# A change to a kernel

A Trainium2 kernel in raw Bass. Each change is traced through the code before it is run; then its result is given, and at the end why.

## The inputs

From the reference program:

~~~python
D_MODEL = 1024
BATCH = 1
SEQ = 512
DEPTH = 1
GRID_W = 64
CTX_LEN = 256
N_MIXERS = 4
D_FF = 4 * D_MODEL
N_MOD = 6
EPS = 1e-6
CONV_W = 3
HG_HEAD_DIM = 128
HG_HEADS = D_MODEL // HG_HEAD_DIM
HG_CHUNK = 32
S5_GROUP = 16
S5_GROUPS = D_MODEL // S5_GROUP
S5_STATE = 64
S5_DT_MIN = 1e-3
S5_DT_MAX = 1e-1
NA_HEADS = 16
NA_HEAD_DIM = D_MODEL // NA_HEADS
NA_ROWS = 8
NA_COLS = 16
NA_STRIP = 2 * NA_COLS
DEPTH_2 = 2
N_ATTN_HEADS = 8
HEAD_DIM = D_MODEL // 16
ATTN_DIM = N_ATTN_HEADS * HEAD_DIM
Q_BLOCK = 128
FORGET_BIAS_MEAN = 3.0
POOL_WINDOWS = (2, 4, 8, 16)
N_POOL_GROUPS = len(POOL_WINDOWS)
POOL_GROUP_DIM = D_MODEL // 8
POOL_DIM = N_POOL_GROUPS * POOL_GROUP_DIM
EVEN_IN_DIM = 3 * ATTN_DIM + N_ATTN_HEADS + POOL_DIM
EVEN_MIX_DIM = ATTN_DIM + POOL_DIM
CONV_DIM = D_MODEL
CONV_WIDTH = 31
D_FF_2 = 2816
FFN_CONV_WIDTH = 3
N_EVEN = (DEPTH_2 + 1) // 2
N_ODD = DEPTH_2 // 2
_drawn_inputs = setup_inputs
def setup_inputs(seed=0):
    out = dict(first_inputs(seed))
    for name, value in second_inputs(seed + 1).items():
        if name != "x":
            out[name + "_2"] = value
    return out
def setup_inputs(seed=0):
    import zlib
    import numpy as np
    out = dict(_drawn_inputs(seed))
    spreads = {}
    factors = {'norm_gains': 3.136,
     'even_q_norm_g_2': 6.268,
     'even_k_norm_g_2': 4.957,
     'odd_dw_b_2': 3.386,
     'odd_ln_b_2': 6.951,
     'ffn_conv_b_2': 3.341,
     'odd_norm_g_2': 3.405,
     'odd_ln_g_2': 3.218}
    for name, (base, spread) in spreads.items():
        noise = np.random.default_rng([zlib.crc32(name.encode()), seed]).standard_normal(out[name].shape)
        drawn = base * np.exp(spread * noise) if base else spread * noise
        out[name] = jnp.asarray(drawn.astype(out[name].dtype))
    for name, factor in factors.items():
        out[name] = (out[name] * factor).astype(out[name].dtype)
    return out
~~~

## The kernel

This version passes the check below. Parts that the changes do not touch are left out, as marked.

~~~python
from contextlib import ExitStack
import concourse.bass as bass
from concourse import mybir
F32 = mybir.dt.float32
F32R = mybir.dt.float32r
ALU = mybir.AluOpType
ACT = mybir.ActivationFunctionType
AX = mybir.AxisListType
ds = bass.ds
P = 128
T = 512
TB = T // P
D = 1024
DC = D // P
# ... lines 15 to 17 left out
HEADS, DH = 8, 64
# ... lines 19 to 22 left out
TAPS_PE = (0, 3, 4, 4, 4, 5, 9, 13)
TAPS_ADD = (10, 10, 10, 10, 10, 10, 9, 7)
TAPS_EARLY = 10
TAPS_DVE = tuple(TAPS - a - b for a, b in zip(TAPS_PE, TAPS_ADD))
# ... lines 27 to 29 left out
UW = 256
MASKED = 1e30
LN_EXP, SILU, SIGMOID = "natural_log_exp_and_others", "silu_and_others", "sigmoid_and_others"
U_SCIN, U_SCOUT, U_MLP = 0, 12, 16
U_EVEN = U_MLP + 32
U_EOUT = U_EVEN + 8
U_PW1 = U_EOUT + 4 + 34
# ... lines 37 to 40 left out
ROWS, TILE_ROWS = {}, []
for _names in ([("ada_b", 48), ("gains", 32), ("sc_conv", 24), ("c", 8)],
# ... lines 43 to 51 left out
    TILE_ROWS.append(_row)
VT = len(TILE_ROWS)
# ... lines 54 to 71 stand in the diff
EVEN_COLUMNS = (1544, 1800, 0, 512, 256, 768, 1024, 1280)
QK_TILES = (0, 1, 4, 5, 2, 3, 6, 7)
POOL_TILES = (0, 1, 4, 5)
S_BANKS, POOL_BANK = (0, 1, 2), 3
def program(nc, i, out):
    ctx = ExitStack()
    with ctx:
        base = (nc.sbuf_base + 63) // 64 * 64
        def at(name, kib, shape, dt=F32):
            return nc.alloc_sbuf_tensor_at(name, shape, dt, offset=base + int(kib * 1024))
        def sem(name):
            return ctx.enter_context(nc.semaphore(name))
        X = at("X", 0, [P, DC, T])
        XH = at("XH", 16, [P, DC, T], F32R)
        XL = at("XL", 32, [P, DC, T], F32R)
        OT = at("OT", 16, [P, TB, T])
# ... lines 88 to 93 stand in the diff
        RAW = at("RAW", 80, [P, 2, 8, UW])
        WH = at("WH", 96, [P, 2, 8, UW], F32R)
# ... lines 96 to 101 stand in the diff
        VCOL = at("VCOL", 145, [P, sum(TILE_ROWS)])
        MACC = at("MACC", 148.5, [P, 6 * D])
# ... lines 104 to 106 left out
        CV = at("CV", 148.5, [P, DC, T])
        ARAW = at("ARAW", 172.5, [P, 2, 8, UW])
        FRAW = at("FRAW", 172.5, [P, 8, P])
        FH = at("FH", 176.5, [P, 8, P], F32R)
        FL = at("FL", 180.5, [P, 8, P], F32R)
        DG = at("DG", 172.5, [P, 2, max(TAPS_PE), P])
# ... lines 113 to 119 left out
        PR = at("PR", 180.5, [P, 2, T])
        PT = at("PT", 188.5, [P, 2, T])
        TA = at("TA", 188.5, [P, 2, T])
        TF = at("TF", 192.5, [P, 2, T])
        POOLED = [at("POOLED0", 186.5, [P, T])] + [at(f"POOLED{g}", 192.5 + 2 * g, [P, T]) for g in (1, 2, 3)]
        CA = at("CA", 188.5, [8, 2, 256 + T])
        ZP = at("ZP", 196.5, [P, 2, 2 + T])
        R = at("R", 200.75, [P, T])
        SQ = at("SQ", 202.75, [P, T])
        IDENT = at("IDENT", 204.75, [P, P], F32R)
        ONES = at("ONES", 205.25, [P, P])
        BD = at("BD", 205.75, [P, P])
        MASK = at("MASK", 206.25, [P, P], F32R)
        small = at("small", 206.75, [P, 136])
        PS_ = ctx.enter_context(nc.psum_tensor("PSUM", [P, 8, T], F32))
        ST_BANK, COL_BANK = 4, 5
        TURN_BANKS, LAST_BANKS = (6, 7, 4, 5), (2, 3, 6, 7)
        TAP_BANKS, SUM_BANK, SQUARE_BANK = ((4, 5), (6, 7)), 4, 5
        def col(name, k=0, n=1):
            t, r = ROWS[name]
            return VCOL[:, ds(k + (TILE_COL[t] + r), n)] if not isinstance(k, int) else \
                VCOL[:, TILE_COL[t] + r + k:TILE_COL[t] + r + k + n]
        def sc_(k, n=1):
            return small[:, k:k + n]
# ... lines 144 to 157 stand in the diff
        s_sqp = sem("square_summed_by_pe")
        s_ss, s_ln, s_r = sem("channel_sum"), sem("ln_of_sum"), sem("rms_ready")
        sp_t, sp_y, sp_h = sem("split_scaled"), sem("split_shifted"), sem("split_hi")
# ... lines 161 to 163 left out
        c_z, c_t, c_y, c_g, c_h = (sem("gconv_" + x) for x in ("cv", "centre", "taps", "gated", "hi"))
# ... lines 165 to 183 left out
        n_c, n_t, n_a, n_h = (sem("ln_" + x) for x in ("centred", "scaled", "silu", "hi"))
        s_zero = sem("pads_cleared")
# ... lines 186 to 205 stand in the diff
                t, r = ROWS[name]
                sp.dma_start(VROW[r:r + n, t, :], ap).then_inc(s_vin if t else s_vin0, 16)
            def r128(ap):
                return ap.rearrange("(r p) -> r p", p=P)
            rows("c", r128(i["c"][0]), 8)
# ... lines 211 to 219 stand in the diff
            rows("ln_g", r128(i["odd_ln_g_2"][0]), 8)
            rows("ln_b", r128(i["odd_ln_b_2"][0]), 8)
            rows("ffn_norm", i["ffn_norm_g_2"].rearrange("g (r p) -> (g r) p", p=P), 16)
            rows("pool_scale", r128(i["even_pool_scale_2"][0]), 4)
            for name in ("q", "k"):
                t, r = ROWS[name + "_g"]
                for half in range(2):
                    sp.dma_start(VROW[r:r + 1, t, half * DH:half * DH + DH], i[f"even_{name}_norm_g_2"]
                                 ).then_inc(s_vin, 16)
# ... lines 229 to 231 left out
            for layer in range(2):
                for tap in range(3):
# ... lines 234 to 256 stand in the diff
                    for j in range(2):
                        load(it * 2 + (U_MLP + 8 * g + j), j, w_in, it * (2 * UW) + (g * D + j * UW))
                with sp.Fori(0, 2) as it:
# ... lines 260 to 276 left out
            def feed_forward(layer):
                up, down = wview("ffn_w_up_2", layer), wview("ffn_w_down_2", layer)
                u = U_FFN[layer]
                for first, steps, kn in GROUPS:
# ... lines 281 to 284 left out
                    with sp.Fori(0, 2) as it:
                        for j in range(2):
                            load(it * 2 + (u + j), j, down, it * (2 * UW) + j * UW, 2 * first, kn)
                    u += 4
            feed_forward(0)
# ... lines 290 to 296 stand in the diff
                for j in range(2):
                    load(it * 2 + (U_PW2 + j), j, pw2, it * (2 * UW) + j * UW)
            feed_forward(1)
            rows_out = out[0].rearrange("(b p) d -> p b d", p=P)
            for n in range(3):
                sp.wait_ge(s_yc, 2 * n + 4)
# ... lines 303 to 308 left out
        def _(pool):
# ... lines 310 to 377 left out
            add_scaled(7)
        @block.scalar
# ... lines 380 to 388 stand in the diff
                act.activation(WH[:, j, a:b, :], RAW[:, j, a:b, :], ACT.Copy).then_inc(s_hi, 1)
            def prep_late(u):
                hi_half(u, 1, 0)
                hi_half(u, 1, 1)
            def square(stat, m, src):
# ... lines 394 to 400 left out
                act.activation(TF[:, m % 2 if isinstance(m, int) else 0, :], src, ACT.Square).then_inc(s_sqr, 1)
            def m_at_least(m, n):
                return not isinstance(m, int) or m >= n
            def rms(stat, scale):
                act.wait_ge(s_ss, stat + 1)
# ... lines 406 to 418 stand in the diff
                    act.activation(XH[:, c, :], TA[:, c % 2, :], ACT.Copy, scale=col(gain, k + c)).then_inc(sp_h, 1)
            def split_unscaled(stat, c, gain, k):
                act.wait_ge(s_xu, 8 * stat + c + 1)
                act.activation(XH[:, c, :], X[:, c, :], ACT.Copy, scale=col(gain, k + c)).then_inc(sp_g, 1)
            act.wait_ge(s_ve, 1)
            act.activation(sc_(S_CS, 8), col("c", 0, 8), ACT.Silu).then_inc(s_cs, 1)
# ... lines 425 to 439 stand in the diff
                        n = 2 * step + c
# ... lines 441 to 447 stand in the diff
                        act.wait_ge(c_g, n + 1)
                        act.activation(HH[:, n, :], TA[:, c, :], ACT.Copy).then_inc(c_h, 1)
# ... lines 450 to 688 left out
            for n in range(3):
                for half in range(2):
                    turned_copy(2 * n + 2 + half, n)
        @block.vector
# ... lines 693 to 699 stand in the diff
                lo_half(u, 1, 0)
                lo_half(u, 1, 1)
            def clear_sum(stat):
                dve.memset(SQ[:, :], 0.0).then_inc(s_sqa, 1)
            def add_square(stat, m):
                dve.wait_ge(s_sqr, 8 * stat + m + 1)
                dve.wait_ge(s_sqa, 9 * summed_before(stat) + 1 + m)
                tt(SQ[:, :], SQ[:, :], TF[:, m % 2, :], ALU.add).then_inc(s_sqa, 1)
# ... lines 708 to 721 stand in the diff
                def scaled(c):
                    tt(TA[:, c % 2, :], X[:, c, :], R[:, :], ALU.mult).then_inc(sp_t, 1)
                scaled(0)
                scaled(1)
                for c in range(DC):
                    dve.wait_ge(sp_h, 8 * m + c + 1)
                    if gain is None:
                        tt(XL[:, c, :], TF[:, c % 2, :], XH[:, c, :].bitcast(F32), ALU.subtract).then_inc(s_x, 1)
                    else:
                        stt(XL[:, c, :], TA[:, c % 2, :], col(gain, k + c), XH[:, c, :].bitcast(F32), ALU.mult,
                            ALU.subtract).then_inc(s_x, 1)
                    if c + 2 < DC:
                        if gain is not None:
                            dve.wait_ge(s_x, (0, 8, 40)[m] + c + 1)
                        scaled(c + 2)
# ... lines 737 to 756 left out
            def residual_window(u, j, n, stat=None, dst=X, first=False, prep=True, gain=None, k=0):
                dve.wait_ge(s_mm, u + 1)
                for c in range(2):
                    d = dst[:, ds(n + c, 1), :] if not isinstance(n, int) else dst[:, n + c:n + c + 1, :]
                    src = PS_[:, 2 * j + c:2 * j + c + 1, :]
# ... lines 762 to 773 left out
                if prep and not (stat is not None and n == 6 and gain is None):
                    lo_half(u + 2, j, 0)
                    lo_half(u + 2, j, 1)
# ... lines 777 to 814 stand in the diff
                elif u % 3 == 1:
                    dve.wait_ge(s_ev, u)
                    for c in range(2):
                        tt(ZP[:, c, 1:T + 1], banks(j, c), TF[:, c, :], ALU.mult).then_inc(c_z, 1)
                    dve.wait_ge(c_z, 2 * step + 2)
                    dve.tensor_copy(sc_(S_DUMP), sc_(S_EPS)).then_inc(s_ev, 1)
                    for tap, off in ((0, 0), (2, 2)):
                        for c in range(2):
# ... lines 823 to 825 left out
                            else:
                                dve.wait_ge(c_y, 4 * step + c + 1)
                            stt(TA[:, c, :], ZP[:, c, off:off + T], col("sc_conv", 8 * tap + n), TA[:, c, :],
                                ALU.mult, ALU.add).then_inc(c_y, 1)
# ... lines 830 to 862 stand in the diff
                with dve.Fori(0, 2) as it:
                    for j in range(2):
                        u = it * 2 + (U_MLP + 8 * g + j)
                        dve.wait_ge(s_mm, u + 1)
# ... lines 867 to 1106 left out
            for b in range(TB):
                dve.wait_ge(s_yr, b + 1)
                tt(XROW[:, b, 3 * UW:D], PS_[:, LAST_BANKS[b], 0:UW], XROW[:, b, 3 * UW:D], ALU.add).then_inc(s_ya, 1)
# ... lines 1110 to 1120 stand in the diff
                    for c in range(2):
                        wh, wl = (w[:, j, k, c * P:c * P + P] for w in (WH, WL))
                        o = PS_[:, 2 * j + c, :]
                        pe.matmul(o, wh, mh[:, k, :], start=(k == 0), stop=False)
                        pe.matmul(o, wh, ml[:, k, :], start=False, stop=False)
                        mm = pe.matmul(o, wl, mh[:, k, :], start=False, stop=(k == kn - 1))
                mm.then_inc(s_mm, 1)
# ... lines 1128 to 1135 left out
            def keep_busy(n, bank=7):
                for _ in range(n):
                    pe.matmul(PS_[:, bank, :], IDENT[:, :].bitcast(F32), VCOL[:, 0:T], start=True, stop=True)
            def channel_sum(stat):
                pe.wait_ge(s_sqa, 9 * summed_before(stat) + 9)
                if stat:
                    pe.wait_ge(s_r, stat)
                pe.matmul(PS_[:, ST_BANK, :], ONES[:, :], SQ[:, :], start=True, stop=True).then_inc(s_ss, 1)
            def square_to_sum(stat, m):
                pe.wait_ge(s_sqr, 8 * stat + m + 1)
# ... lines 1146 to 1203 stand in the diff
            for g in range(4):
                x_units(U_MLP + 8 * g, 4, 8)
                h_units(U_MLP + 8 * g + 4, 4, 8 + 8 * g)
            keep_busy(2)
# ... lines 1208 to 1219 stand in the diff
                pe.matmul(o, FH[:, k, :], XL[:, k, :], start=False, stop=False)
                mm = pe.matmul(o, FL[:, k, :], XH[:, k, :], start=False, stop=(k == 7))
                if k == 7:
                    mm.then_inc(s_f, 1)
                for c in range(2):
                    wh, wl = (w[:, 0, k, c * P:c * P + P] for w in (WH, WL))
# ... lines 1226 to 1228 left out
                    mm = pe.matmul(o, wl, XH[:, k, :], start=False, stop=(k == 7))
# ... lines 1230 to 1234 left out
            for b in range(TB):
                mm = pe.matmul(PS_[:, ST_BANK, b:b + 1], R[0:1, b * P:b * P + P], ONES[0:1, 0:1], start=True, stop=True)
# ... lines 1237 to 1245 left out
                if p >= 3:
                    head_sums(2 * (p - 3))
# ... lines 1248 to 1254 stand in the diff
                        xh, xl = (x[:, k, b * P:b * P + P] for x in (XH, XL))
                        pe.matmul(o, xh, WH[:, j, k, :], start=(k == 0), stop=False)
                        pe.matmul(o, xl, WH[:, j, k, :], start=False, stop=False)
                        mm = pe.matmul(o, xh, WL[:, j, k, :], start=False, stop=(k == 7))
                mm.then_inc(s_mm, 1)
# ... lines 1260 to 1265 left out
            for s in range(4 * HEADS + 3):
# ... lines 1267 to 1287 left out
                if s >= 3:
# ... lines 1289 to 1292 left out
                    for b in range(k % 4 + 1):
                        mm = pe.matmul(PS_[:, 6 + k % 2, 0:DH], PT[:, k % 2, b * P:b * P + P],
# ... lines 1295 to 1302 left out
            def out_chunk(u, n):
                j = u % 2
                if n < 4:
                    k, xh, xl = 4 + n, HHP[:, POOL_TILES[n], :], HLP[:, POOL_TILES[n], :]
# ... lines 1307 to 1313 stand in the diff
                for c in range(2):
                    wh, wl = (w[:, j, k, c * P:c * P + P] for w in (WH, WL))
# ... lines 1316 to 1318 left out
                    mm = pe.matmul(o, wl, xh, start=False, stop=(n == 7))
# ... lines 1320 to 1331 left out
                for n in range(4, 8):
                    out_chunk(u, n)
# ... lines 1334 to 1339 stand in the diff
                    if first == 0:
                        product(u, 0, XH, XL, 8, s_x, 32 if layer == 0 else 56, (ST_F0, ST_F1)[layer])
                        product(u + 1, 1, XH, XL, 8, s_x, 32 if layer == 0 else 56)
                        x_units(u + 2, 2 * steps - 2, 32 if layer == 0 else 56)
# ... lines 1344 to 1351 stand in the diff
            def turned(nth, n):
                for half in range(2):
                    bank = TURN_BANKS[(nth + half) % 4]
                    for b in range(2):
                        for c in range(2):
                            tr = pe.transpose(PS_[:, bank, b * UW + c * P:b * UW + c * P + P],
                                              X[:, 2 * n + c, (2 * half + b) * P:(2 * half + b) * P + P], IDENT[:, :].bitcast(F32))
                    tr.then_inc(s_yt, 1)
# ... lines 1360 to 1367 stand in the diff
                pe.wait_ge(s_ev, u + 2)
# ... lines 1369 to 1375 stand in the diff
                        pe.wait_ge(s_yc, 4)
                        turned(6, 2)
# ... lines 1378 to 1380 left out
                    for k in range(kn):
# ... lines 1382 to 1384 left out
                        mm = pe.matmul(o, xh, WL[:, j, k, :], start=False, stop=(k == kn - 1))
# ... lines 1386 to 1390 left out
            def taps(n):
# ... lines 1392 to 1397 left out
                for k in range(TAPS_PE[n]):
                    pe.wait_ge(g_d, first + (k + 1))
                    tap = TAPS - TAPS_PE[n] + k
                    mm = pe.matmul(o, DG[:, n % 2, k, :], UPAD[:, n, tap:tap + T], start=(k == 0),
                                   stop=(n == 1 and k == TAPS_PE[n] - 1))
                if n >= 2:
                    mm = pe.matmul(o, MASK[:, :].bitcast(F32), CV[:, 0, :], start=False, stop=True)
                mm.then_inc(g_m, 1)
            def unit_with_taps(n):
                u, j = U_PW1 + n, n % 2
# ... lines 1408 to 1414 stand in the diff
                    for c in range(2):
                        wh, wl = (w[:, j, k, c * P:c * P + P] for w in (WH, WL))
# ... lines 1417 to 1419 left out
                        mm = pe.matmul(o, wl, XH[:, k, :], start=False, stop=(k == 7))
# ... lines 1421 to 1434 left out
            for n in range(POOL_SUMS + 1, DC):
                pe.wait_ge(g_x, n + 1)
                mm = pe.matmul(PS_[:, SUM_BANK, :], ONES[:, :], CV[:, n, :], start=False, stop=(n == DC - 1))
                if n == DC - 1:
                    mm.then_inc(n_1, 1)
                pe.wait_ge(n_q, n + 1)
                pe.matmul(PS_[:, SQUARE_BANK, :], ONES[:, :], TA[:, n % 2, :], start=False, stop=(n == DC - 1)
                          ).then_inc(n_s, 1)
# ... lines 1443 to 1449 stand in the diff
                        for j in units:
                            for c in range(2):
                                wh, wl = (w[:, j, k, c * P:c * P + P] for w in (WH, WL))
# ... lines 1453 to 1455 left out
                                mm = pe.matmul(o, wl, HH[:, k, :], start=False, stop=(k == 7))
# ... lines 1457 to 1482 left out
~~~

## The check

Each version is built for the chip and then run in the instruction-level simulator with its race detector on. The run must end, and the outputs must be finite and agree with the reference within bounds. A version can fail by a data race, a semaphore race, a deadlock, NaN or inf, wrong values, a read of memory that it has not written, or a refusal by the build. The simulator fills memory that was never written with NaN and refuses most reads of bytes that still belong to an earlier tile.

## Change 1, to the kernel above

~~~diff
--- before.py
+++ after.py
@@ -54,18 +54,20 @@
 TILE_COL = [sum(TILE_ROWS[:t]) for t in range(VT)]
 S_EPS, S_BF, S_CS, S_MOD, S_DUMP = 0, 1, 2, 10, 58
 S_MN, S_RS, S_RR = 112, 120, 128
-S_GS0, S_MG0, S_GS1, S_MG1, S_Q8, S_RT = 66, 74, 82, 90, 98, 100
+S_GS0, S_MG0, S_GS1, S_MG1, S_Q8, S_RT, S_B1 = 66, 74, 82, 90, 98, 100, 104
 ST_X0, ST_Y0, ST_X1, ST_Y1, ST_X2, ST_F0, ST_X3, ST_F1 = range(8)
-def summed(a):
-    return (a // 2 + 1, (a + 1) // 2) if a < 8 else (a - 3, 4)
-def window_mods(u):
-    first = 8 + u + (u + 2) // 3
-    return range(first, first + (2 if u % 3 == 0 else 1))
+FIRST = 3
+WINDOW_MODS = {2: (8,), 3: (9, 10), 4: (11,), 5: (12,), 6: (13, 14), 7: (15,), 8: (16,), 9: (17, 18), 10: (19,),
+               11: (20,), 12: (21,), 13: (22,), 14: (23,)}
+def halves(u, n):
+    return u * 2 + (n - 2 * FIRST)
+def pieces(i, u):
+    return FIRST * i + u + 1
 def scaled_tap(n, k):
     return sum(TAPS_ADD[:n]) + k
 def added_tap(n, k):
     return scaled_tap(n, k) - n - 1
-SUMMED_BY_PE = (ST_X1, ST_X2)
+SUMMED_BY_PE = (ST_X0, ST_X1, ST_X2)
 def summed_before(stat):
     return stat - sum(other < stat for other in SUMMED_BY_PE)
 ROOT_LATE = (ST_X2, ST_F0, ST_F1)
@@ -88,6 +90,9 @@
         HH = at("HH", 48, [P, 8, T], F32R)
         HL = at("HL", 64, [P, 8, T], F32R)
         VROW = at("VROW", 48, [P, VT, P])
+        RAW_3 = at("RAW_3", 56, [P, 8, UW])
+        WH_3 = at("WH_3", 64, [P, 8, UW], F32R)
+        WL_3 = at("WL_3", 72, [P, 8, UW], F32R)
         CR = at("CR", 48, [97, HEADS, T])
         UP = at("UP", 64, [P, 4, 16 + T])
         PA = at("PA", 72.5, [P, 2, 16 + T])
@@ -96,6 +101,7 @@
         WL = at("WL", 112, [P, 2, 8, UW], F32R)
         Y = at("Y", 128, [P, DC, T])
         XROW = at("XROW", 128, [P, TB, D])
+        ARAW_2 = at("ARAW_2", 128, [P, 2, 8, UW])
         QK = at("QK", 128, [P, 8, T])
         HHP = at("HHP", 128, [P, 8, T], F32R)
         UPAD = at("UPAD", 128, [P, DC, PADU + T])
@@ -144,14 +150,16 @@
         s_raw = [sem("unit_loaded_even"), sem("unit_loaded_odd")]
         s_gate = [sem("gate_columns_loaded_even"), sem("gate_columns_loaded_odd")]
         s_hi, s_lo = sem("half_unit_hi"), sem("half_unit_lo")
+        s_raw0, s_hi0, s_lo0 = sem("first_pieces_loaded"), sem("first_piece_hi"), sem("first_piece_lo")
         s_mm, s_ev = sem("unit_multiplied"), sem("unit_banks_emptied")
         s_x, s_h = sem("input_chunk_ready"), sem("hidden_chunk_ready")
         s_xin = sem("x_rows_loaded")
         s_vin0, s_vin, s_vin2 = sem("first_vectors_loaded"), sem("vectors_loaded"), sem("bf_loaded")
         s_const, s_const0 = sem("constants_ready"), sem("constants_cleared")
-        s_xt, s_xe, s_vt, s_ve = sem("x_turned"), sem("x_copied"), sem("vectors_turned"), sem("vectors_copied")
+        s_xt, s_vt, s_ve = sem("x_turned"), sem("vectors_turned"), sem("vectors_copied")
         s_cs, s_sm = sem("silu_c"), sem("small_vector_step")
         s_ar = [sem("mod_weights_even"), sem("mod_weights_odd")]
+        s_ar2 = [sem("mod_weights_2_scale"), sem("mod_weights_2_shift")]
         s_ad, s_as, s_ap = sem("mod_unit_summed"), sem("mod_step"), sem("mod_unit_multiplied")
         s_ac = sem("mod_columns")
         s_xu, s_sqr, s_sqa = sem("chunk_to_square"), sem("chunk_squared"), sem("square_sum_step")
@@ -186,20 +194,40 @@
         s_yt, s_out = sem("out_turned"), sem("out_stored")
         s_yc, s_yr, s_ya = sem("turned_columns_copied"), sem("last_rows_multiplied"), sem("last_rows_added")
         block = ctx.enter_context(nc.Block())
+        def first_unit(u, i):
+            k = slice(2 * i, 2 * i + 2)
+            if u < 2:
+                return RAW[:, u, k, :], WH[:, u, k, :], WL[:, u, k, :]
+            return RAW_3[:, k, :], WH_3[:, k, :], WL_3[:, k, :]
         def wview(name, layer=0):
             return i[name][layer].rearrange("(k p) n -> p k n", p=P)
         @block.sync
         def _(sp):
             def load(u, j, w, c0, k0=0, kn=8):
-                if not (isinstance(u, int) and u < 2):
-                    sp.wait_ge(s_lo, u * 2 - 2)
+                if isinstance(u, int) and u < FIRST + 2:
+                    sp.wait_ge(s_lo0, pieces(3, u % 2))
+                else:
+                    sp.wait_ge(s_lo, halves(u - 2, 2))
                 sp.dma_start(RAW[:, j, 0:kn, :], w[:, k0:k0 + kn, ds(c0, UW)]).then_inc(s_raw[j], 16)
             def load_mod(a):
-                if a in (3, 5, 7, 9):
-                    sp.wait_ge(s_ap, summed(a - 2)[1])
-                elif a >= 2:
-                    sp.wait_ge(s_ad, summed(a - 2)[0])
+                if a == 9:
+                    sp.wait_ge(s_ap, 3)
+                else:
+                    sp.wait_ge(s_ad, 3 if a == 8 else a - 5)
                 sp.dma_start(ARAW[:, a % 2], ada[:, :, a * UW:a * UW + UW]).then_inc(s_ar[a % 2], 16)
+            def load_first_mod(i, part):
+                a = (4 + i, i)[part]
+                if i == 1:
+                    sp.wait_ge(s_xt, DC)
+                elif i >= 2:
+                    sp.wait_ge((s_ad, s_ap)[part], i - 1)
+                dst, done = ((ARAW, s_ar), (ARAW_2, s_ar2))[i % 2]
+                sp.dma_start(dst[:, part], ada[:, :, a * UW:a * UW + UW]).then_inc(done[part], 16)
+            def load_first_pieces(i):
+                for u in range(FIRST):
+                    sp.dma_start(first_unit(u, i)[0], scin[:, 2 * i:2 * i + 2, order[u]:order[u] + UW]).then_inc(s_raw0, 16)
+            scin, scout = wview("sc_w_in"), wview("sc_w_out")
+            order = (D, 2 * D, 0)
             ada = wview("ada_w")
             x_rows = i["x"][0].rearrange("(b p) d -> p b d", p=P)
             def rows(name, ap, n):
@@ -211,9 +239,16 @@
             rows("ada_b", r128(i["ada_b"][0]), 48)
             rows("gains", i["norm_gains"][0].rearrange("g (r p) -> (g r) p", p=P), 32)
             rows("sc_conv", i["sc_conv"][0].rearrange("g (r p) -> (g r) p", p=P), 24)
-            load_mod(0)
-            load_mod(1)
+            load_first_mod(0, 0)
             sp.dma_start(XROW[:, :, :], x_rows).then_inc(s_xin, 16)
+            load_first_mod(0, 1)
+            load_first_pieces(0)
+            load_first_mod(1, 0)
+            load_first_mod(1, 1)
+            load_first_pieces(1)
+            load_first_mod(2, 0)
+            load_first_mod(2, 1)
+            load_first_pieces(2)
             rows("even_norm", r128(i["even_norm_g_2"][0]), 8)
             rows("odd_norm", r128(i["odd_norm_g_2"][0]), 8)
             rows("dw_b", r128(i["odd_dw_b_2"][0]), 8)
@@ -234,23 +269,20 @@
                     rows(f"fw{layer}{tap}", r128(i["ffn_conv_w_2"][layer, tap]), 2 * NG)
                 rows(f"fb{layer}", r128(i["ffn_conv_b_2"][layer]), 2 * NG)
             sp.dma_start(small[0:8, S_BF:S_BF + 1], i["even_b_f_2"].rearrange("a h -> h a")).then_inc(s_vin2, 16)
-            scin, scout = wview("sc_w_in"), wview("sc_w_out")
-            order = (D, 2 * D, 0)
-            load(0, 0, scin, order[0])
-            load(1, 1, scin, order[1])
-            for a in range(2, 8):
-                load_mod(a)
-            for u in range(2, 16):
+            load_first_mod(3, 0)
+            load_first_mod(3, 1)
+            load_first_pieces(3)
+            for u in range(FIRST, 16):
                 if u < 12:
                     load(u, u % 2, scin, order[u % 3] + u // 3 * UW)
                 else:
                     load(u, u % 2, scout, (u - 12) * UW)
-                if u < 4:
-                    load_mod(6 + u)
-                else:
-                    for a in window_mods(u - 4):
-                        if a + 2 < 24:
-                            load_mod(a + 2)
+                if u == FIRST + 1:
+                    load_mod(8)
+                    load_mod(9)
+                for a in WINDOW_MODS.get(u - 4, ()):
+                    load_mod(a + 2)
+            load_mod(23)
             w_in, w_out = wview("mlp_w_in"), wview("mlp_w_out")
             for g in range(4):
                 with sp.Fori(0, 2) as it:
@@ -290,7 +322,7 @@
             pw1, pw2 = wview("odd_w_pw1_2"), wview("odd_w_pw2_2")
             pw1 = pw1.rearrange("p k (h n) -> p k h n", h=2)
             for n in range(DC):
-                sp.wait_ge(s_lo, (U_PW1 + n) * 2 - 2)
+                sp.wait_ge(s_lo, halves(U_PW1 + n - 2, 2))
                 sp.dma_start(RAW[:, n % 2, :, 0:P], pw1[:, :, 0, n * P:n * P + P]).then_inc(s_raw[n % 2], 16)
                 sp.dma_start(RAW[:, n % 2, :, P:UW], pw1[:, :, 1, n * P:n * P + P]).then_inc(s_gate[n % 2], 16)
             with sp.Fori(0, 2) as it:
@@ -380,9 +412,8 @@
         def _(act):
             def hi_half(u, j, half, kn=8):
                 if half == 0:
-                    if not (isinstance(u, int) and u < 2):
-                        act.wait_ge(s_mm, u - 1)
-                    act.wait_ge(s_raw[j], (u - j) * 8 + 16)
+                    act.wait_ge(s_mm, u - 1)
+                    act.wait_ge(s_raw[j], u * 8 - (16, 8)[j])
                     if isinstance(u, int) and U_PW1 <= u < U_PW2:
                         act.wait_ge(s_gate[j], (u - U_PW1 - j) * 8 + 16)
                 a, b = (0, 4) if half == 0 else (4, kn)
@@ -406,13 +437,18 @@
                 act.activation(R[:, :], PS_[:, ST_BANK, :], ACT.Ln, bias=sc_(S_EPS), scale=scale).then_inc(s_ln, 1)
                 act.wait_ge(s_ln, stat + 1)
                 act.activation(R[:, :], R[:, :], ACT.Exp, scale=-0.5).then_inc(s_r, 1)
-            def split_shift(m, gs, sh):
-                for c in range(DC):
+            def split_shift(m, gs, sh, chunks=range(DC)):
+                for c in chunks:
                     act.wait_ge(sp_t, 8 * m + c + 1)
                     act.activation(TF[:, c % 2, :], TA[:, c % 2, :], ACT.Identity, scale=sc_(gs + c),
                                    bias=sc_(sh + c)).then_inc(sp_y, 1)
                     act.wait_ge(sp_y, 8 * m + c + 1)
                     act.activation(XH[:, c, :], TF[:, c % 2, :], ACT.Copy).then_inc(sp_h, 1)
+            def first_hi(i):
+                for u in range(FIRST):
+                    raw, hi, lo = first_unit(u, i)
+                    act.wait_ge(s_raw0, 16 * FIRST * (i + 1))
+                    act.activation(hi, raw, ACT.Copy).then_inc(s_hi0, 1)
             def split(m, gain, k):
                 for c in range(DC):
                     act.wait_ge(sp_t, 8 * m + c + 1)
@@ -425,15 +461,17 @@
             act.preload_act_table_set(LN_EXP)
             for c in range(DC):
                 square(ST_X0, c, X[:, c, :])
+            first_hi(0)
             act.wait_ge(s_const, 1)
             rms(ST_X0, 1.0 / D)
-            for u in range(2):
-                hi_half(u, u, 0)
-                hi_half(u, u, 1)
-            act.wait_ge(s_sm, 3)
-            split_shift(0, S_GS0, S_MOD)
+            for i in range(4):
+                act.wait_ge(s_sm, 3 * i + 4)
+                split_shift(0, S_GS0, S_MOD, (2 * i, 2 * i + 1))
+                if i < 3:
+                    first_hi(i + 1)
             for u in range(12):
-                hi_half(u + 2, u % 2, 0)
+                if u:
+                    hi_half(u + 2, u % 2, 0)
                 step = u // 3
                 if u % 3 == 1:
                     for c in range(2):
@@ -441,7 +479,10 @@
                         act.wait_ge(c_z, n + 1)
                         act.activation(TA[:, c, :], ZP[:, c, 1:T + 1], ACT.Copy, scale=col("sc_conv", 8 + n)
                                        ).then_inc(c_t, 1)
-                hi_half(u + 2, u % 2, 1)
+                if u:
+                    hi_half(u + 2, u % 2, 1)
+                if u == 2:
+                    act.wait_ge(s_vt, VT)
                 if u % 3 == 2:
                     for c in range(2):
                         n = 2 * step + c
@@ -693,7 +734,7 @@
         def _(dve):
             tt, stt = dve.tensor_tensor, dve.scalar_tensor_tensor
             def lo_half(u, j, half, kn=8):
-                dve.wait_ge(s_hi, u * 2 + (half + 1))
+                dve.wait_ge(s_hi, halves(u, half + 1))
                 a, b = (0, 4) if half == 0 else (4, kn)
                 tt(WL[:, j, a:b, :], RAW[:, j, a:b, :], WH[:, j, a:b, :].bitcast(F32), ALU.subtract).then_inc(s_lo, 1)
             def prep_late(u):
@@ -708,14 +749,21 @@
             def banks(j, c):
                 return PS_[:, 2 * j + c, :]
             def mod_unit(a):
-                dve.wait_ge(s_ar[a % 2], 16 * (a // 2 + 1))
+                i = a - 4
+                if i in (1, 3):
+                    src, landed, n = ARAW_2[:, 0], s_ar2[0], i // 2 + 1
+                elif i < 4:
+                    src, landed, n = ARAW[:, 0], s_ar[0], i // 2 + 1
+                else:
+                    src, landed, n = ARAW[:, a % 2], s_ar[a % 2], a // 2 - 1
+                dve.wait_ge(landed, 16 * n)
                 dst = MACC[:, a * UW:a * UW + UW]
                 for k in range(8):
-                    w, s = ARAW[:, a % 2, k, :], sc_(S_CS + k)
+                    w, s = src[:, k, :], sc_(S_CS + k)
                     if k == 0:
                         dve.tensor_scalar(dst, w, s, None, ALU.mult).then_inc(s_as, 1)
                         continue
-                    dve.wait_ge(s_as, 7 * (summed(a)[0] - 1) + k)
+                    dve.wait_ge(s_as, 7 * i + k)
                     stt(dst, w, s, dst, ALU.mult, ALU.add).then_inc(s_as if k < 7 else s_ad, 1)
             def split(m, gs=None, gain=None, k=0):
                 dve.wait_ge(s_r, (ST_X0, ST_X1, ST_X3)[m] + 1)
@@ -777,38 +825,53 @@
                 if stat is not None and gain is None:
                     add_square(stat, n)
                     add_square(stat, n + 1)
-            for t in range(VT):
+            def turned_vectors(t):
                 n = TILE_ROWS[t]
                 dve.wait_ge(s_vt, t + 1)
-                dve.tensor_copy(VCOL[:, TILE_COL[t]:TILE_COL[t] + n], PS_[:, 6 + t % 2, 0:n]).then_inc(s_ve, 1)
-                if t == 0:
-                    dve.wait_ge(s_const, 7)
-                    clear_sum(ST_X0)
-                    dve.wait_ge(s_cs, 1)
-                    mod_unit(0)
-                    for c in range(DC):
-                        dve.wait_ge(s_xt, c + 1)
-                        dve.tensor_copy(X[:, c, :], PS_[:, c % 4, :]).then_inc(s_xe, 1)
-                        dve.wait_ge(s_xe, c + 1)
-                        dve.tensor_copy(sc_(S_DUMP), sc_(S_EPS)).then_inc(s_xu, 1)
-                        if c >= 1:
-                            add_square(ST_X0, c - 1)
-                    add_square(ST_X0, DC - 1)
-            for a in (2, 4, 6):
-                mod_unit(a)
-            for u in range(2):
-                lo_half(u, u, 0)
-                lo_half(u, u, 1)
-            dve.wait_ge(s_ac, 1)
-            tt(sc_(S_MOD, 16), PS_[:, COL_BANK, 0:16], col("ada_b", 0, 16), ALU.add).then_inc(s_sm, 1)
-            dve.wait_ge(s_sm, 1)
+                dve.tensor_copy(VCOL[:, TILE_COL[t]:TILE_COL[t] + n], PS_[:, 4 + t % 2, 0:n]).then_inc(s_ve, 1)
+            def scaled_x(c):
+                tt(TA[:, c % 2, :], X[:, c, :], R[:, :], ALU.mult).then_inc(sp_t, 1)
+            def first_lo(i):
+                for u in range(FIRST):
+                    raw, hi, lo = first_unit(u, i)
+                    dve.wait_ge(s_hi0, pieces(i, u))
+                    tt(lo, raw, hi.bitcast(F32), ALU.subtract).then_inc(s_lo0, 1)
+            turned_vectors(0)
+            dve.wait_ge(s_const, 7)
+            dve.wait_ge(s_ve, 1)
+            dve.tensor_scalar(sc_(S_B1, 8), col("ada_b", 8, 8), 1.0, None, ALU.add).then_inc(s_sm, 1)
+            dve.wait_ge(s_cs, 1)
+            mod_unit(4)
+            for c in range(DC):
+                dve.wait_ge(s_xt, c + 1)
+                dve.tensor_copy(X[:, c, :], PS_[:, c % 4, :]).then_inc(s_xu, 1)
+            first_lo(0)
+            dve.wait_ge(s_r, ST_X0 + 1)
+            scaled_x(0)
+            scaled_x(1)
+            for i in range(4):
+                dve.wait_ge(s_ap, i + 1)
+                dve.wait_ge(s_ac, i + 1)
+                for n in (2 * i, 2 * i + 1):
+                    dve.tensor_scalar(sc_(S_GS0 + n), PS_[:, COL_BANK, 8 + n:9 + n], sc_(S_B1 + n), col("gains", n),
+                                      ALU.add, ALU.mult).then_inc(s_sm, 1)
+                tt(sc_(S_MOD + 2 * i, 2), PS_[:, COL_BANK, 2 * i:2 * i + 2], col("ada_b", 2 * i, 2), ALU.add).then_inc(s_sm, 1)
+                for c in (2 * i, 2 * i + 1):
+                    dve.wait_ge(sp_h, c + 1)
+                    tt(XL[:, c, :], TF[:, c % 2, :], XH[:, c, :].bitcast(F32), ALU.subtract).then_inc(s_x, 1)
+                if i < 3:
+                    scaled_x(2 * i + 2)
+                    scaled_x(2 * i + 3)
+                    mod_unit(5 + i)
+                    first_lo(i + 1)
+            for t in range(1, VT):
+                turned_vectors(t)
             dve.wait_ge(s_ve, VT)
-            stt(sc_(S_GS0, 8), sc_(S_MOD + 8, 8), 1.0, col("gains", 0, 8), ALU.add, ALU.mult).then_inc(s_sm, 1)
             dve.tensor_scalar(sc_(S_Q8), col("q_g"), -DH ** -0.5, None, ALU.mult).then_inc(s_sm, 1)
-            split(0)
             for u in range(12):
                 step, j = u // 3, u % 2
                 dve.wait_ge(s_mm, u + 1)
+                bank = 6 if u == 2 else 2 * j
                 if u % 3 == 0:
                     dve.tensor_copy(TF[:, 0, :], banks(j, 0))
                     dve.tensor_copy(TF[:, 1, :], banks(j, 1)).then_inc(s_ev, 1)
@@ -830,33 +893,36 @@
                 else:
                     for c in range(2):
                         dve.wait_ge(c_y, 4 * step + 3 + c)
-                        tt(TA[:, c, :], banks(j, c), TA[:, c, :], ALU.mult).then_inc(c_g, 1)
+                        tt(TA[:, c, :], PS_[:, bank + c, :], TA[:, c, :], ALU.mult).then_inc(c_g, 1)
                     dve.wait_ge(c_g, 2 * step + 2)
                     dve.tensor_copy(sc_(S_DUMP), sc_(S_EPS)).then_inc(s_ev, 1)
-                lo_half(u + 2, j, 0)
-                lo_half(u + 2, j, 1)
+                if u:
+                    lo_half(u + 2, j, 0)
+                    lo_half(u + 2, j, 1)
                 if u % 3 == 2:
                     for c in range(2):
                         n = 2 * step + c
                         dve.wait_ge(c_h, n + 1)
                         tt(HL[:, n, :], TA[:, c, :], HH[:, n, :].bitcast(F32), ALU.subtract).then_inc(s_h, 1)
-                for a in window_mods(u):
+                for a in WINDOW_MODS.get(u, ()):
                     mod_unit(a)
             clear_sum(ST_Y0)
             for u in range(12, 16):
                 residual_window(u, u % 2, 2 * (u - 12), ST_Y0, Y, first=True)
-            dve.wait_ge(s_ac, 2)
+                for a in WINDOW_MODS.get(u, ()):
+                    mod_unit(a)
+            dve.wait_ge(s_ac, 5)
             tt(sc_(S_MOD + 16, 8), PS_[:, COL_BANK, 16:24], col("ada_b", 16, 8), ALU.add).then_inc(s_sm, 1)
-            dve.wait_ge(s_sm, 4)
+            dve.wait_ge(s_sm, 15)
             tt(sc_(S_MG0, 8), sc_(S_MOD + 16, 8), col("gains", 8, 8), ALU.mult).then_inc(s_sm, 1)
-            dve.wait_ge(s_sm, 5)
+            dve.wait_ge(s_sm, 16)
             post_norm(ST_Y0, 0, S_MG0)
-            dve.wait_ge(s_ac, 3)
+            dve.wait_ge(s_ac, 6)
             tt(sc_(S_MOD + 24, 24), PS_[:, COL_BANK, 24:48], col("ada_b", 24, 24), ALU.add).then_inc(s_sm, 1)
-            dve.wait_ge(s_sm, 6)
+            dve.wait_ge(s_sm, 17)
             stt(sc_(S_GS1, 8), sc_(S_MOD + 32, 8), 1.0, col("gains", 16, 8), ALU.add, ALU.mult).then_inc(s_sm, 1)
             tt(sc_(S_MG1, 8), sc_(S_MOD + 40, 8), col("gains", 24, 8), ALU.mult).then_inc(s_sm, 1)
-            dve.wait_ge(s_sm, 8)
+            dve.wait_ge(s_sm, 19)
             split(1)
             prep_late(U_MLP + 1)
             for g in range(4):
@@ -1110,11 +1176,10 @@
         @block.tensor
         def _(pe):
             def product(u, j, mh, ml, kn=8, ready=None, base_=0, stat=None):
-                if not (isinstance(u, int) and u < 2):
-                    pe.wait_ge(s_ev, u - 1)
+                pe.wait_ge(s_ev, u - 1)
                 for k in range(kn):
                     if k == 0 or k == 4:
-                        pe.wait_ge(s_lo, u * 2 + (k // 4 + 1))
+                        pe.wait_ge(s_lo, halves(u, k // 4 + 1))
                     pe.wait_ge(ready, base_ + k + 1)
                     if stat is not None and k == 5:
                         channel_sum(stat)
@@ -1146,58 +1211,93 @@
                 pe.matmul(PS_[:, ST_BANK, :], ONES[:, :], TF[:, m % 2, :], start=(m == 0), stop=(m == DC - 1)
                           ).then_inc(s_sqp if m < DC - 1 else s_ss, 1)
             def channel_sum_of_squares(stat):
-                pe.wait_ge(s_r, stat)
+                if stat:
+                    pe.wait_ge(s_r, stat)
                 for m in range(DC):
                     square_to_sum(stat, m)
-            def mod_product(a):
-                pe.wait_ge(s_ar[a % 2], 16 * (a // 2 + 1))
-                pe.wait_ge(s_cs, 1)
-                for n in range(2):
-                    for k in range(8):
-                        mm = pe.matmul(PS_[:, COL_BANK, 2 * a + n:2 * a + n + 1], ARAW[:, a % 2, k, n * P:n * P + P],
-                                       sc_(S_CS + k), start=(k == 0), stop=(k == 7))
-                mm.then_inc(s_ap, 1)
+            def shift_products(i, first, last):
+                src, landed = ((ARAW, s_ar), (ARAW_2, s_ar2))[i % 2]
+                if first == 0:
+                    pe.wait_ge(landed[1], 16 * (i // 2 + 1))
+                    pe.wait_ge(s_cs, 1)
+                for step in range(first, last):
+                    n, k = step // 8, step % 8
+                    mm = pe.matmul(PS_[:, COL_BANK, 2 * i + n:2 * i + n + 1], src[:, 1, k, n * P:n * P + P],
+                                   sc_(S_CS + k), start=(k == 0), stop=(k == 7))
+                if last == 16:
+                    mm.then_inc(s_ap, 1)
             def mod_columns(n0, n1):
                 for n in range(n0, n1):
                     mm = pe.matmul(PS_[:, COL_BANK, n:n + 1], MACC[:, n * P:n * P + P], ONES[:, 0:1], start=True, stop=True)
                 mm.then_inc(s_ac, 1)
+            def scale_columns(i):
+                pe.wait_ge(s_ad, i + 1)
+                mod_columns(8 + 2 * i, 10 + 2 * i)
+            def turn_vectors(t):
+                n = TILE_ROWS[t]
+                if t >= 2:
+                    pe.wait_ge(s_ve, t - 1)
+                pe.transpose(PS_[:, 4 + t % 2, 0:n], VROW[0:n, t, :], IDENT[0:n, 0:n].bitcast(F32)).then_inc(s_vt, 1)
+            def first_product(u, k):
+                raw, hi, lo = first_unit(u, k // 2)
+                mm = None
+                for c in range(2):
+                    wh, wl = (w[:, k % 2, c * P:c * P + P] for w in (hi, lo))
+                    o = PS_[:, (0, 2, 6)[u] + c, :]
+                    pe.matmul(o, wh, XH[:, k, :], start=(k == 0), stop=False)
+                    pe.matmul(o, wh, XL[:, k, :], start=False, stop=False)
+                    mm = pe.matmul(o, wl, XH[:, k, :], start=False, stop=(k == 7))
+                return mm
             pe.wait_ge(s_const, 7)
             pe.wait_ge(s_vin0, 16 * 4)
-            for t in range(VT):
-                n = TILE_ROWS[t]
-                if t == 1:
-                    pe.wait_ge(s_vin, 16 * (7 + 4 + 2 + 8))
-                if t >= 2:
-                    pe.wait_ge(s_ve, t - 1)
-                pe.transpose(PS_[:, 6 + t % 2, 0:n], VROW[0:n, t, :], IDENT[0:n, 0:n].bitcast(F32)).then_inc(s_vt, 1)
-                if t == 0:
-                    pe.wait_ge(s_xin, 16)
-                    for c in range(DC):
-                        if c >= 4:
-                            pe.wait_ge(s_xe, c - 3)
-                        for b in range(TB):
-                            tr = pe.transpose(PS_[:, c % 4, b * P:b * P + P], XROW[:, b, c * P:c * P + P], IDENT[:, :].bitcast(F32))
-                        tr.then_inc(s_xt, 1)
-                    mod_product(1)
-                    channel_sum(ST_X0)
-            for a in (3, 5, 7):
-                mod_product(a)
-            pe.wait_ge(s_ad, 4)
-            for n in (0, 1, 4, 5, 8, 9, 12, 13):
-                mm = pe.matmul(PS_[:, COL_BANK, n:n + 1], MACC[:, n * P:n * P + P], ONES[:, 0:1], start=True, stop=True)
-            mm.then_inc(s_ac, 1)
-            pe.wait_ge(s_xe, 8)
-            pe.wait_ge(s_ve, VT)
-            keep_busy(2)
-            for u in range(12):
+            turn_vectors(0)
+            for _ in range(18):
+                pe.matmul(PS_[:, 7, 0:P], IDENT[:, :].bitcast(F32), IDENT[:, :].bitcast(F32), start=True, stop=True)
+            pe.wait_ge(s_xin, 16)
+            for c in range(DC):
+                if c >= 4:
+                    pe.wait_ge(s_xu, c - 3)
+                for b in range(TB):
+                    tr = pe.transpose(PS_[:, c % 4, b * P:b * P + P], XROW[:, b, c * P:c * P + P],
+                                      IDENT[:, :].bitcast(F32))
+                tr.then_inc(s_xt, 1)
+            pe.wait_ge(s_ve, 1)
+            for m in range(DC):
+                square_to_sum(ST_X0, m)
+                shift_products(0, 2 * m, 2 * m + 2)
+            scale_columns(0)
+            for i in range(4):
+                pe.wait_ge(s_x, 2 * i + 1)
+                if i < 3:
+                    for u in range(FIRST):
+                        pe.wait_ge(s_lo0, pieces(i, u))
+                        first_product(u, 2 * i)
+                        shift_products(i + 1, (0, 6, 11)[u], (6, 11, 16)[u])
+                    scale_columns(i + 1)
+                    pe.wait_ge(s_x, 2 * i + 2)
+                    for u in range(FIRST):
+                        first_product(u, 2 * i + 1)
+                else:
+                    for u in range(FIRST):
+                        pe.wait_ge(s_lo0, pieces(i, u))
+                        first_product(u, 6)
+                        pe.wait_ge(s_x, 8)
+                        first_product(u, 7).then_inc(s_mm, 1)
+                        if u == 0:
+                            pe.wait_ge(s_vin, 16 * (7 + 4 + 2 + 8))
+                            pe.wait_ge(s_sm, 13)
+                            pe.wait_ge(s_r, ST_X0 + 1)
+                            for t in range(1, VT):
+                                turn_vectors(t)
+            for u in range(FIRST, 12):
                 product(u, u % 2, XH, XL, 8, s_x, 0)
             for u in range(12, 16):
                 product(u, u % 2, HH, HL, 8, s_h, 0)
             pe.wait_ge(s_ad, 20)
-            pe.wait_ge(s_sm, 1)
+            pe.wait_ge(s_sm, 13)
             mod_columns(16, 24)
             channel_sum(ST_Y0)
-            pe.wait_ge(s_sm, 4)
+            pe.wait_ge(s_sm, 15)
             mod_columns(24, 48)
             channel_sum_of_squares(ST_X1)
             keep_busy(4)
@@ -1208,12 +1308,12 @@
             channel_sum(ST_Y1)
             keep_busy(3)
             pe.wait_ge(s_fl, 1)
-            pe.wait_ge(s_sm, 6)
+            pe.wait_ge(s_sm, 17)
             pe.wait_ge(s_r, ST_X2)
             pe.wait_ge(s_ev, U_EVEN - 1)
             for k in range(8):
                 if k == 0 or k == 4:
-                    pe.wait_ge(s_lo, U_EVEN * 2 + (k // 4 + 1))
+                    pe.wait_ge(s_lo, halves(U_EVEN, k // 4 + 1))
                 pe.wait_ge(s_x, 16 + k + 1)
                 o = PS_[:, COL_BANK, :]
                 pe.matmul(o, FH[:, k, :], XH[:, k, :], start=(k == 0), stop=False)
@@ -1248,7 +1348,7 @@
             for j in range(2):
                 u = U_EVEN + 6 + j
                 pe.wait_ge(s_ev, u - 1)
-                pe.wait_ge(s_lo, 2 * u + 2)
+                pe.wait_ge(s_lo, halves(u, 2))
                 for b in range(TB):
                     o = PS_[:, 2 * j + b // 2, b % 2 * UW:b % 2 * UW + UW]
                     for k in range(8):
@@ -1307,7 +1407,7 @@
                 else:
                     k, xh, xl = n - 4, HH[:, n - 4, :], HL[:, n - 4, :]
                 if n == 0:
-                    pe.wait_ge(s_lo, 2 * u + 2)
+                    pe.wait_ge(s_lo, halves(u, 2))
                     if u >= U_EOUT + 2:
                         pe.wait_ge(s_ev, u - 1)
                 pe.wait_ge(s_x, 24 + n + 1)
@@ -1334,6 +1434,21 @@
             for u in (U_EOUT + 2, U_EOUT + 3):
                 for n in range(8):
                     out_chunk(u, n)
+            def first_two(u, base_, kn):
+                for k0, k1, j in ((0, 4, 0), (0, 4, 1), (4, kn, 0), (4, kn, 1)):
+                    if k0 == 0:
+                        pe.wait_ge(s_ev, u + j - 1)
+                    pe.wait_ge(s_lo, halves(u + j, k0 // 4 + 1))
+                    for k in range(k0, k1):
+                        pe.wait_ge(s_h, base_ + k + 1)
+                        for c in range(2):
+                            wh, wl = (w[:, j, k, c * P:c * P + P] for w in (WH, WL))
+                            o = PS_[:, 2 * j + c, :]
+                            pe.matmul(o, wh, HH[:, k, :], start=(k == 0), stop=False)
+                            pe.matmul(o, wh, HL[:, k, :], start=False, stop=False)
+                            mm = pe.matmul(o, wl, HH[:, k, :], start=False, stop=(k == kn - 1))
+                    if k1 == kn:
+                        mm.then_inc(s_mm, 1)
             def feed_forward(layer):
                 u, h = U_FFN[layer], 40 + 22 * layer
                 for first, steps, kn in GROUPS:
@@ -1344,8 +1459,12 @@
                     else:
                         x_units(u, 2 * steps, 32 if layer == 0 else 56)
                     u += 2 * steps
-                    if layer == 0 or first + steps < 11:
+                    if first + steps < 11:
                         h_units(u, 4, h + 2 * first, kn)
+                    elif layer == 0:
+                        first_two(u, h + 2 * first, kn)
+                        product(u + 2, 0, HH, HL, kn, s_h, h + 2 * first)
+                        product(u + 3, 1, HH, HL, kn, s_h, h + 2 * first)
                     else:
                         last_columns(u, h + 2 * first, kn)
                     u += 4
@@ -1360,8 +1479,7 @@
             def last_columns(u, base_, kn):
                 pe.wait_ge(s_ev, u - 6)
                 turned(0, 3)
-                product(u, u % 2, HH, HL, kn, s_h, base_)
-                product(u + 1, (u + 1) % 2, HH, HL, kn, s_h, base_)
+                first_two(u, base_, kn)
                 pe.wait_ge(s_ev, u + 1)
                 turned(2, 0)
                 product(u + 2, u % 2, HH, HL, kn, s_h, base_)
@@ -1369,7 +1487,7 @@
                 pe.wait_ge(s_yc, 2)
                 turned(4, 1)
                 j = (u + 3) % 2
-                pe.wait_ge(s_lo, (u + 3) * 2 + 2)
+                pe.wait_ge(s_lo, halves(u + 3, 2))
                 for b in range(TB):
                     if b == 2:
                         pe.wait_ge(s_ev, u + 3)
@@ -1408,7 +1526,7 @@
                 pe.wait_ge(s_ev, u - 1)
                 for k in range(8):
                     if k == 0 or k == 4:
-                        pe.wait_ge(s_lo, u * 2 + (k // 4 + 1))
+                        pe.wait_ge(s_lo, halves(u, k // 4 + 1))
                     if k == 4 and n >= 2:
                         taps(n - 1)
                     pe.wait_ge(s_x, 40 + k + 1)
@@ -1443,7 +1561,7 @@
             def two_units(u, base_):
                 pe.wait_ge(s_ev, u)
                 for j in range(2):
-                    pe.wait_ge(s_lo, (u + j) * 2 + 2)
+                    pe.wait_ge(s_lo, halves(u + j, 2))
                 for first, last, units in ((0, 5, (0, 1)), (5, 8, (0,)), (5, 8, (1,))):
                     for k in range(first, last):
                         pe.wait_ge(s_x, base_ + k + 1)
~~~

### Trace

1. The diff, in order.
 - Constants: `S_B1`=104, `FIRST`=3, `WINDOW_MODS`, `halves`, `pieces`; ST_X0 joins `SUMMED_BY_PE`.
 - SBUF: `RAW_3` 56-64, `WH_3` 64-72, `WL_3` 72-80, `ARAW_2` 128-144 KiB.
 - Semaphores: `s_raw0`, `s_hi0`, `s_lo0`, `s_ar2` added; `s_xe` removed.
 - Sync queue: the first three units load in four pieces, the first mod weights alternate ARAW and ARAW_2, `load` and `load_mod` are recounted.
 - ScalarE: `first_hi`, and `split_shift` in pairs of chunks.
 - VectorE: `mod_unit` recounted, `first_lo`, GS columns from bank 5, vector tiles turned late through banks 4 and 5, `s_sm` recounted.
 - TensorE: sum of squares for X0 in bank 4, `shift_products` and `scale_columns` in bank 5, `first_product` in banks 0-3, 6, 7, and `first_two` near the end.

2. Do the new SBUF aliases collide? ARAW_2 is 2*8*256*4 = 16 KiB, exactly over XROW. Its first load follows `sp.wait_ge(s_xt, DC)`, so all eight x transposes have read XROW. VCOL holds at most 3.5 KiB = 896 columns, which suggests roughly seven tiles of 512 bytes in VROW, well short of 56 KiB, though the tile table itself is left out. HH chunks 0 and 1 (48-52 KiB) overlie VROW; `act.wait_ge(s_vt, VT)` at u == 2 precedes them. HL chunk 0 overlies WH_3; VectorE writes it after `dve.wait_ge(s_mm, u + 1)` = 3, when unit 2 is multiplied. These close. S_B1 takes columns 104-111, below S_MN at 112.

3. Are the mod weights overwritten early? ARAW[:,0]: a=4, then a=6 after s_ad >= 1 (mod_unit(4) done), then a=8 after s_ad >= 3 (mod_unit(6) done). ARAW[:,1]: a=0, a=2 after s_ap >= 1, a=9 after s_ap >= 3. ARAW_2: a=5/1, then a=7/3 after s_ad, s_ap >= 2. The waits `16 * n` give n=1, 2, then for a=8 and 9 `a // 2 - 1` = 3, the third load on each semaphore. In every case the next load on that semaphore is issued only after the previous was waited for and consumed. Middle: load_mod(10) waits 5, which mod_unit(8), i=4, supplies in window 2. Last: load_mod(23) waits 18, supplied by a=21. a=23 makes s_ad 20, the value PE waits for. Closed.

4. The pieces' semaphore. The sync queue issues, for i=0, three DMAs with `.then_inc(s_raw0, 16)`, then `load_first_mod(1, 0)`, whose only wait is `s_xt >= 8`, then three more DMAs for i=1 on the same `s_raw0`. Does anything make the first three land before the next three are issued? `s_xt` comes from PE's transposes, which wait for s_const, s_vin0, s_xin and s_xu. None depends on s_raw0. `load_first_mod(2, ...)` waits s_ad >= 1 and s_ap >= 1; s_ad comes from mod_unit(4), before the squares, and s_ap from shift_products(0), which follows squares that ScalarE emits before `first_hi(0)`. So pieces 2 can be issued too. Up to nine DMAs, 144 counts, are free to arrive.

5. The wait is `act.wait_ge(s_raw0, 16 * FIRST * (i + 1))`, 48 for i=0. Could same-queue order save it? The Trainium skill's DMA page says completion is not FIFO per issuing engine, and that two DMAs in flight sharing a semaphore can let a wait pass before the earlier has fully landed; it asks for one semaphore per in-flight slot. With 32 + 15 counts from group 0 and one from group 1, 48 is reached with a share of group 0 missing. The wait can thus be met by different increments. ScalarE's `activation(hi, raw)` would then also read RAW not ordered after its DMA. For i=1 the threshold 96 has the same trouble with pieces 2. Pieces 3 are issued after s_ap >= 2, which PE reaches after s_lo0 >= 3, so only the wait of 48 is then past. Threshold 192 is the full total and sound.

6. Contrast with the other counters: `s_raw[j]` loads wait `s_lo` for the previous unit of that parity; s_vin is waited at 16 * 21, s_vin0 at 16 * 4, the totals that wait names. Neither pattern excuses s_raw0.

7. Unit counts from u=3. `halves(3,1)` = 1; `load(3,1)` waits s_lo0 >= 11, `load(4,0)` waits 10, so RAW's pieces have been read. s_raw waits: u=3 gives 24-8=16; u=4 gives 32-16=16; u=5 gives 32. Product(3) waits s_ev >= 2, banks 2-3 emptied by unit 1; product(4) waits 3, banks 0-1 emptied by unit 0. Unit 2 sits in banks 6-7 and is read there through `bank = 6`. Closed.

8. Bank 5 between TensorE and VectorE: VectorE reads it after s_ap, s_ac >= i+1. PE's next writes follow `pe.wait_ge(s_x, 2 * i + 1)`. That increment follows sp_h, which follows ScalarE's wait on `s_sm >= 3*i+4`, after the reads. Vector tiles from t=1 on enter bank 5 only after s_sm >= 13 = 1 + 4*3, and bank 4 after s_r >= 1, when the Ln read is over. mod_columns(16, 24) waits s_ad >= 20, after the vector copies. No collision found. Accumulation: the column groups in bank 5 close before the next start, and the product groups use separate banks.

9. Statistics: the s_xu increment now sits on the X copy itself. square_to_sum(0, 7) increments s_ss to 1 for rms. summed_before(ST_Y0) = 0, so channel_sum waits 9, matching one memset and eight adds. The body of `square`, where it waits for s_sqp, is left out, so its base for ST_X0 is not judged.

10. Split order: XL c reads TF after sp_h; scaled_x(2i+2) follows both XL writes, so ScalarE's later TF write waits through sp_t. The s_sm sequence 1, 4, 7, 10, 13, 14 (Q8), 15, 16, 17, 19 matches the new waits. Deadlock: ScalarE's first_hi(0) needs only DMAs issued after s_xt-free steps, and first_lo(0) precedes the waits for s_r. No cycle seen.

11. `first_two` waits `s_ev >= u + j - 1` and `halves(u + j, 1 or 2)` per half, with s_h per chunk, in banks 0-3; the last half increments s_mm for j=0, then j=1. Closed.

12. Ranking: the fault met first is s_raw0, whose wait for 48 (and then 96) can be met by increments of later pieces' DMAs. It holds structurally from the first ScalarE preparation, whatever values result. A data race on RAW is its consequence; the semaphore finding comes at the wait itself. The remaining doubt is whether the detector takes DMAs of one queue as ordered. The forecast is a semaphore race.

Verdict before the run: it fails with a semaphore race (chance of passing: 27 in 100).

### Result

The version failed with a semaphore race.

~~~text
SemaphoreRace: Activation (I-1370) waits for semaphore $106 first_pieces_loaded >= 48, which can be met by SP (I-116) (incremented it to 16), SP (I-117) (incremented it to 32), SP (I-118) (incremented it to 48) and also by SP (I-123) (incremented it to 64), SP (I-124) (incremented it to 80), SP (I-125) (incremented it to 96): on hardware the wait may pass after either.
~~~

## Trying a fix

Steps 4 and 5 found this fault. ScalarE's wait for $106 >= 48 belongs to piece group 0 (I-116 to I-118), and I-123 to I-125 of group 1 can fill it. Groups 1 and 2 at 96 share the slip, so each group needs its own completion count.

~~~diff
--- before.py
+++ after.py
@@ -151,5 +151,6 @@
         s_gate = [sem("gate_columns_loaded_even"), sem("gate_columns_loaded_odd")]
         s_hi, s_lo = sem("half_unit_hi"), sem("half_unit_lo")
-        s_raw0, s_hi0, s_lo0 = sem("first_pieces_loaded"), sem("first_piece_hi"), sem("first_piece_lo")
+        s_raw0 = [sem(f"first_pieces_loaded_{group}") for group in range(4)]
+        s_hi0, s_lo0 = sem("first_piece_hi"), sem("first_piece_lo")
         s_mm, s_ev = sem("unit_multiplied"), sem("unit_banks_emptied")
         s_x, s_h = sem("input_chunk_ready"), sem("hidden_chunk_ready")
@@ -226,5 +227,5 @@
             def load_first_pieces(i):
                 for u in range(FIRST):
-                    sp.dma_start(first_unit(u, i)[0], scin[:, 2 * i:2 * i + 2, order[u]:order[u] + UW]).then_inc(s_raw0, 16)
+                    sp.dma_start(first_unit(u, i)[0], scin[:, 2 * i:2 * i + 2, order[u]:order[u] + UW]).then_inc(s_raw0[i], 16)
             scin, scout = wview("sc_w_in"), wview("sc_w_out")
             order = (D, 2 * D, 0)
@@ -448,5 +449,5 @@
                 for u in range(FIRST):
                     raw, hi, lo = first_unit(u, i)
-                    act.wait_ge(s_raw0, 16 * FIRST * (i + 1))
+                    act.wait_ge(s_raw0[i], 16 * FIRST)
                     act.activation(hi, raw, ACT.Copy).then_inc(s_hi0, 1)
             def split(m, gain, k):
~~~

Each of the four semaphores now receives exactly three increments of 16, and its wait asks for all 48, so no later DMA can stand in for an earlier one. No DMA is delayed, so no new cycle arises. Three more semaphores are taken, with part of the list left out. The likelier risk is a second fault hidden until now, such as the base of the left-out s_sqp wait for ST_X0; the printed counts otherwise close. Chance of passing: 80 in 100.

The patched version passed the check.

The run confirms that separate counts per group clear the report, and no later fault showed; the left-out base in `square` gave no trouble. The patched version was not run on a chip. The patch cures the fault, adds no wait and gives up only three semaphores. Group 2's own wait for 144, which group 3 could help fill, is mended by the patch too.

## Why change 1 failed

The deciding rule is in the message, "on hardware the wait may pass after either", and in the Trainium skill's DMA page: where DMAs in flight share a semaphore, a wait for the earlier ones alone can pass before they have landed.

Before the change, the first two units had one semaphore each, `s_raw[0]` and `s_raw[1]`, and each later load on either waited on `s_lo` until the unit before it there was converted. The hazard is real on hardware: by that page ScalarE could convert part of `RAW` or `RAW_3` before it lands.

The trace in hindsight. The forecast of a semaphore race was right. Steps 4 and 5 decided it, and their reading of the issue order and of the counts holds. Step 5 passes over the wait of 144: pieces 3 are issued after `s_ad` and `s_ap` reach 2, neither of which needs pieces 2 landed, so 144 is exposed like 96. The result settles step 12's doubt for this wait, since the detector does not take the increments that these DMAs of one queue make on one semaphore as ordered. Step 2 estimated the tile count because the table is left out, and step 9 left the base in `square` unjudged; the patched version keeps both unchanged.

To carry over. When groups of DMAs add to one semaphore, check for each wait below the final total that every later group is issued after that wait, or after the counted DMAs have completed; sharing an issuing queue does not order their completions.
